# A change to a kernel

A Trainium2 kernel in raw Bass. Each change is traced through the code before it is run; then its result is given, and at the end why.

## The inputs

From the reference program:

~~~python
D_MODEL = 1024
BATCH = 1
SEQ = 1024
DEPTH = 1
CHUNK = 64
N_META = 16
D_MIX = D_MODEL
D_A = D_MIX // 2
HEAD_A = 64
H_A = D_A // HEAD_A
LORA_W = 64
LORA_A = 64
LORA_G = 128
DECAY_SCALE = math.exp(-0.5)
GN_EPS_A = 64e-5
D_B = D_MIX - D_A
H_B = 4
HEAD_B = D_B // H_B
ROPE_BASE = 10000.0
GN_EPS_B = 1e-5
P_A = 3 * D_A + LORA_W + LORA_A + LORA_G
P_B = 4 * D_B
P_IN = P_A + P_B
N_GROUPS = 4
EXPERTS_PER_GROUP = 8
N_EXPERTS = N_GROUPS * EXPERTS_PER_GROUP
TOP_K = 2
D_EXPERT = 512
MOE_BLOCK = 128
NORM_EPS = 1e-6
kernel_name = 'hybrid_rwkv7_retention_hmoe'
_drawn_inputs = setup_inputs
def setup_inputs(seed: int = 0) -> dict:
    key = jax.random.key(seed)
    ks = iter(jax.random.split(key, 32))
    f32 = jnp.float32
    nrm = lambda shape, scale: jax.random.normal(next(ks), shape, f32) * scale
    D = D_MODEL
    return {
        'x': nrm((BATCH, SEQ, D), 1.0),
        'meta_tokens': nrm((N_META, D), 1.0),
        'norm_mix': 1.0 + nrm((DEPTH, D), 0.02),
        'w_in': nrm((DEPTH, D, P_IN), D ** -0.5),
        'shift_mu': jax.random.uniform(next(ks), (DEPTH, P_A), f32, 0.1, 0.9),
        'decay_w0': jax.random.uniform(next(ks), (DEPTH, D_A), f32, -3.0, 3.0),
        'decay_up': nrm((DEPTH, LORA_W, D_A), 0.5 * LORA_W ** -0.5),
        'iclr_a0': nrm((DEPTH, D_A), 0.5),
        'iclr_up': nrm((DEPTH, LORA_A, D_A), 0.5 * LORA_A ** -0.5),
        'gate_up': nrm((DEPTH, LORA_G, D_A), LORA_G ** -0.5),
        'k_k': 0.85 + nrm((DEPTH, D_A), 0.05),
        'k_a': 1.0 + nrm((DEPTH, D_A), 0.05),
        'r_k': nrm((DEPTH, D_A), 0.1),
        'ln_w_a': 1.0 + nrm((DEPTH, D_A), 0.02),
        'ln_b_a': nrm((DEPTH, D_A), 0.02),
        'gn_w_b': 1.0 + nrm((DEPTH, D_B), 0.02),
        'w_out': nrm((DEPTH, D_MIX, D), D_MIX ** -0.5),
        'norm_ffn': 1.0 + nrm((DEPTH, D), 0.02),
        'router_group_w': nrm((DEPTH, D, N_GROUPS), D ** -0.5),
        'router_group_b': nrm((DEPTH, N_GROUPS), 0.01),
        'router_expert_w': nrm((DEPTH, D, N_EXPERTS), D ** -0.5),
        'router_expert_b': nrm((DEPTH, N_EXPERTS), 0.01),
        'moe_w_gate': nrm((DEPTH, N_EXPERTS, D, D_EXPERT), D ** -0.5),
        'moe_w_up': nrm((DEPTH, N_EXPERTS, D, D_EXPERT), D ** -0.5),
        'moe_w_down': nrm((DEPTH, N_EXPERTS, D_EXPERT, D), D_EXPERT ** -0.5),
        'norm_final': 1.0 + nrm((D,), 0.02),
    }
def setup_inputs(seed=0):
    import zlib
    import numpy as np
    out = dict(_drawn_inputs(seed))
    spreads = {}
    factors = {'k_k': 12.132,
     'ln_w_a': 11.381,
     'ln_b_a': 12.337,
     'gn_w_b': 9.553,
     'router_group_b': 19.445,
     'router_expert_b': 21.707,
     'norm_final': 7.85,
     'norm_ffn': 3.857}
    for name, (base, spread) in spreads.items():
        noise = np.random.default_rng([zlib.crc32(name.encode()), seed]).standard_normal(out[name].shape)
        drawn = base * np.exp(spread * noise) if base else spread * noise
        out[name] = __import__('jax').numpy.asarray(drawn.astype(out[name].dtype))
    for name, factor in factors.items():
        out[name] = (out[name] * factor).astype(out[name].dtype)
    return out
~~~

## The kernel

This version passes the check below. Parts that the changes do not touch are left out, as marked.

~~~python
from contextlib import ExitStack
import math
import numpy as np
import concourse.bass as bass
from concourse import mybir
F32, F32R, I32 = mybir.dt.float32, mybir.dt.float32r, mybir.dt.int32
ACT = mybir.ActivationFunctionType
ALU = mybir.AluOpType
X = mybir.AxisListType.X
P = 128
D = 1024
KD = D // P
SEQ = 1024
N_META = 16
NT = SEQ // P + 1
NTX = SEQ // P
TOK = N_META + SEQ
ROWS = NT * P
C = 64
# ... lines 20 to 23 left out
N_GROUPS, PER_GROUP, NE = 4, 8, 32
NR = N_GROUPS + NE
DE = 512
KE = DE // P
DECAY = math.exp(-0.5)
EXTRA = (2 * SEQ - 1) // P
NBLK = NE + EXTRA
# ... lines 31 to 45 left out
    one = lambda at: np.arange(at, at + P)
# ... lines 47 to 117 left out
def fills():
# ... lines 119 to 127 left out
    return {name: i for i, name in enumerate(order)}
FILL = fills()
# ... lines 130 to 135 stand in the diff
        def sem(name):
            if name not in sems:
# ... lines 138 to 144 stand in the diff
            return stack.enter_context(nc.sbuf_tensor(name, shape, dt))
        scr = lambda name, shape, dt=F32: nc.dram_tensor(name, shape, dt, kind="Internal").ap()
# ... lines 147 to 149 left out
        h2_dram = scr("h2_rows", (SEQ, D))
        u2_dram = scr("u2_rows", (SEQ, D))
        y_dram = scr("y_slots", (NBLK * P, D))
        ps = top.enter_context(nc.psum_tensor("ps", [P, 8, 512], F32))
# ... lines 154 to 161 left out
        def two_names(stack, name, shape, dt, other, other_shape, other_dt=F32):
            at = -(-nc.sbuf_base // 32) * 32
            first = tile(stack, name, shape, dt)
            assert nc.sbuf_base == at + 4 * math.prod(shape[1:])
            return first, nc.alloc_sbuf_tensor_at(other, other_shape, other_dt, offset=at)
# ... lines 167 to 169 left out
        slot_row, count = tile(top, "slot_row", [P, NBLK], I32), tile(top, "count", [P, NE])
        route_consts = tile(top, "route_consts", [P, NROUTE])
        def route_cst(name):
            a, b = ROUTE_AT[name]
            return route_consts[:, a:b]
        slots, weight = tile(top, "slots", [P, 2, NTX], I32), tile(top, "weight", [P, 2, NTX])
        extra = tile(top, "extra", [1, 1 + EXTRA], I32)
        gap = -nc.sbuf_base % 512
# ... lines 178 to 184 stand in the diff
ZEROS_FROM = 4
def project(nc, d, env):
    sem, tile, ps, ident, consts, half, cst = (env[k] for k in ("sem", "tile", "ps", "ident", "consts", "half", "cst"))
    two_names, fm_dram, tm_dram, tm_meta_dram, decay = (env[k] for k in ("two_names", "fm_dram", "tm_dram", "tm_meta_dram", "decay"))
    y_dram = env["y_dram"]
    with ExitStack() as s:
# ... lines 191 to 235 left out
        h_in = [tm[:, 0, :]] + [ap[:, 0:D] for ap in (k, tw, ta, cum, e_neg, kk, k2, b)]
# ... lines 237 to 264 left out
        with nc.Block() as block:
# ... lines 266 to 408 left out
                def high(t):
                    w = N_META if t == 0 else P
                    b_ = 3 + 2 * (t % 2)
                    act.wait_ge(sem("u_turned"), t + 1)
                    act.activation(u_hi[:, :, tile_cols(t)].rearrange("p (a k) t -> p a k t", a=2),
                                   ps[:, b_:b_ + 2, 0:4 * w].rearrange("p a (k t) -> p a k t", k=4),
                                   ACT.Copy).then_inc(sem("u_hi_ready"), 1)
# ... lines 416 to 647 left out
                def norm(t):
                    w = N_META if t == 0 else P
                    dve.wait_ge(sem("rstd_ready"), t + 1)
                    if t == 0:
                        dve.wait_ge(sem("gain_loaded"), 16)
                    if t >= 4:
                        dve.wait_ge(sem("u_turned"), t - 3)
                    dve.scalar_tensor_tensor(u[t % 4][0:w, :], h_in[t][0:w, :], stat[0:w, 2, t:t + 1], gain[0:w, :],
                                             ALU.mult, ALU.mult).then_inc(sem("u_ready"), 1)
# ... lines 657 to 662 left out
                def low(n):
                    dve.wait_ge(sem("w_hi_ready"), n + 1)
                    dve.tensor_tensor(w_lo[n % 3][:], w_raw[n % 3][:], w_hi[n % 3][:].bitcast(F32), ALU.subtract
                                      ).then_inc(sem("w_lo_ready"), 1)
# ... lines 667 to 874 left out
                dve.wait_ge(sem("consts_loaded"), 16)
# ... lines 876 to 954 left out
            def _(pe):
# ... lines 956 to 1093 left out
                pe.wait_ge(sem("consts_loaded"), 16)
# ... lines 1095 to 1129 left out
                            turn_block(("rv", i - 1), rv[(i - 1) % 2])
# ... lines 1131 to 1136 stand in the diff
        env[k] for k in ("fm_dram", "tm_dram", "tm_meta_dram", "h2_dram", "u2_dram", "y_dram", "half", "logits", "decay"))
# ... lines 1138 to 1143 stand in the diff
            if nc.sbuf_base <= first_at < nc.sbuf_base + 4 * math.prod(shape):
                tile(s, "first_features", [P, (first_at - nc.sbuf_base) // 4 + 4 * len(FM_NAMES) * P + 12 * N_META])
            return tile(s, name, [P, *shape], dt)
# ... lines 1147 to 1149 left out
        assert NTX % 2 == 0 and nc.sbuf_base == weights_at + 2 * 4 * KD * DE
        v_even, gate_bonus, r_even = sb("v_even", DA), sb("gate_bonus", 2, DA), sb("r_even", 4, P)
        w_hi = tile(s, "w_out_hi", [P, KD, D], F32R)
        w_lo, w_raw = env["two_names"](s, "w_out_lo", [P, KD, D], F32R, "w_out_raw", [P, KD, D])
        assert nc.sbuf_base <= first_at
        router_w = sb("router_w", KD, NR)
        gain, router_b, ffn_gain = sb("norm_ffn_rows", D), sb("router_b", NR), sb("ffn_gain", KD)
        h_in, h2, u2, h2_t = sb("h_res", D), sb("h2", D), sb("u2", D), sb("h2_t", KD, P)
        a_hi, a_lo, b_hi, b_lo = (sb(n, 4, P, dt=F32R) for n in ("a_hi", "a_lo", "b_hi", "b_lo"))
        ld_t, ld, lo, rb_t, rk_t, l2, inv, y = (sb(n, DA) for n in ("ld_t", "ld", "lo", "rb_t", "rk_t", "l2", "inv", "y"))
        l8, rz_t, q_m, x_m, x_t, x2_t, x_p, scratch = l2, l2, ak_t, ld_t, ld, l4_t, lo, sb("scratch", DA)
        y_sq = ret_sq = crossed = memory_d = scratch
        z0, m_t = sb("z0", 2, DA), sb("m_t", 2, DA // 2)
# ... lines 1163 to 1167 left out
        both, load = [sb(f"both{i}", NE) for i in range(2)], [sb(f"load{i}", NE) for i in range(2)]
        e_log, pick, top = sb("t_log", NE), sb("t_pick", NE), sb("route_top", 4)
        is_slot, in_slot = [sb(f"is_slot{j}", P) for j in range(2)], [sb(f"in_slot{j}", NE) for j in range(2)]
        slot_sum = sb("slot_sum", NE)
        (m_ld_t, m_ld, m_ak_t, m_l2, m_l2_t, m_l4, m_l4_t, m_l8) = (h2[0:N_META, i * P:(i + 1) * P] for i in range(8))
        m_inv, m_q, m_w = u2[0:N_META, 0:P], u2[0:N_META, P:P + DA], h_in[0:N_META, 0:DA]
        def feat(t, name):
            i = FM_NAMES.index(name) * 4
            rows = r_even[:] if name == "r" and t % 2 == 0 else fm1[:, i:i + 4, :]
            return rows.rearrange("p q t -> p (q t)")
        def toks(t, name):
            i = TM_NAMES.index(name) - TM_NAMES.index("gate")
            if i >= 0:
                return gate_bonus[:, i, :]
            return v_even[:] if name == "v" and t % 2 == 0 else tm[:, TM_NAMES.index(name), :]
# ... lines 1183 to 1202 left out
        with nc.Block() as block:
            @block.sync
            def _(sp):
                def load_fm(t, first, last):
                    cols = slice(N_META + (t - 1) * P, N_META + t * P)
# ... lines 1208 to 1210 left out
                def load_tm(t, first, last):
                    a, b = TM_NAMES.index(first), TM_NAMES.index(last) + 1
                    rows = gate_bonus[:].rearrange("p a c -> p (a c)") if first == "gate" else tm[:, a:b, :].rearrange("p a c -> p (a c)")
# ... lines 1214 to 1217 left out
                def store_h2(n):
                    sp.wait_ge(sem("h2_ready"), 2 * n)
                    sp.dma_start(h2_dram[(n - 1) * P:n * P, :], h2[:]).then_inc(sem("h2_stored"), 16)
                def store_u2(n):
                    sp.wait_ge(sem("u2_ready"), n)
                    sp.dma_start(u2_dram[(n - 1) * P:n * P, :], u2[:]).then_inc(sem("u2_stored"), 16)
# ... lines 1224 to 1267 left out
                        sp.dma_start(first_raw[i][:, k, :], d[name][0][:, k, :]).then_inc(sem("first_weights_loaded"), 16)
                        sp.wait_ge(sem("first_weights_loaded"), 16 * (4 * i + q + 1))
# ... lines 1270 to 1290 left out
                    sp.wait_ge(sem("n_m_done"), t)
# ... lines 1292 to 1299 stand in the diff
            @block.gpsimd
            def _(pool):
# ... lines 1302 to 1311 left out
                for k in range(4):
                    pool.wait_ge(sem("w_out_hi_ready"), k + 1)
                    pool.tensor_tensor(w_lo[:, k, :], w_raw[:, k, :], w_hi[:, k, :].bitcast(F32), ALU.subtract).then_inc(sem("w_out_lo_ready_a"), 1)
                for t in range(2, NT):
                    rstd_a(t - 1)
                    rstd_b(t)
# ... lines 1318 to 1323 stand in the diff
                    act.wait_ge(sem(after), count)
                    act.activation(dst, src, ACT.Copy).then_inc(sem(done), 1)
# ... lines 1326 to 1331 left out
                def mean_square(n):
                    act.wait_ge(sem("h2_ready"), 2 * n)
                    if n > 1:
                        act.wait_ge(sem("u2_stored"), 16 * (n - 1))
                    act.activation(u2[:], h2[:], ACT.Square, scale=D ** -0.5, accum_out=stat[:, 7, 2:3]).then_inc(sem("h2_mean_square"), 1)
# ... lines 1337 to 1390 left out
                act.wait_ge(sem("consts_loaded"), 16)
                for t in range(1, NT):
                    body(t)
# ... lines 1394 to 1399 stand in the diff
                    dve.tensor_tensor(dst, a, b, op).then_inc(sem(done), 1)
# ... lines 1401 to 1435 left out
                def a_variance(n):
# ... lines 1437 to 1441 left out
                    dve.tensor_reduce(stat[:, 1, :], heads(y_sq[:]), X, ALU.add).then_inc(sem("a_sum_sq"), 1)
# ... lines 1443 to 1454 stand in the diff
                    tt(a_lo[:].rearrange("p k t -> p (k t)"), ps[:, 7, :], a_hi[:].rearrange("p k t -> p (k t)").bitcast(F32), ALU.subtract, "a_lo_ready")
                def low_b(t, bank):
                    dve.wait_ge(sem("b_hi_ready"), t)
                    tt(b_lo[:].rearrange("p k t -> p (k t)"), ps[:, bank, :], b_hi[:].rearrange("p k t -> p (k t)").bitcast(F32), ALU.subtract, "b_lo_ready")
# ... lines 1459 to 1472 stand in the diff
                def norm(n):
                    dve.wait_ge(sem("h2_ready"), 2 * n)
                    dve.wait_ge(sem("rstd_h"), n)
                    dve.wait_ge(sem("router_loaded"), 16 * 6)
                    dve.scalar_tensor_tensor(u2[:], h2[:], stat[:, 7, 1:2], gain[:], ALU.mult, ALU.mult).then_inc(sem("u2_ready"), 1)
                def scaled_router():
                    dve.wait_ge(sem("router_loaded"), 16 * 6)
                    tt(router_w[:], router_w[:], ffn_gain[:].unsqueeze(2).to_broadcast([P, KD, NR]), ALU.mult, "router_scaled")
                def logits_of(n):
                    dve.wait_ge(sem("router_done"), n)
                    dve.wait_ge(sem("rstd_h"), n)
                    dve.scalar_tensor_tensor(logits[:, n - 1, :], ps[:, 6, 0:NR], stat[:, 7, 1:2], router_b[:], ALU.mult, ALU.add
                                             ).then_inc(sem("logits_ready"), 1)
# ... lines 1486 to 1495 left out
                def choose_group(n):
                    dve.wait_ge(sem("logits_ready"), n)
                    group = pick[:, 0:N_GROUPS]
                    first_of_max(group, top[:, 1:2], logits[:, n - 1, 0:N_GROUPS], route_cst("group_prio"), group)
                    step(dve.tensor_scalar(group, group, BIG, -BIG, ALU.mult, ALU.add))
                    step(dve.tensor_tensor(heads(e_log[:], N_GROUPS), heads(logits[:, n - 1, N_GROUPS:NR], N_GROUPS),
                                           group.unsqueeze(2).to_broadcast([P, N_GROUPS, PER_GROUP]), ALU.add))
# ... lines 1503 to 1524 left out
                def rows(n, bank=6):
                    dve.wait_ge(sem("rows_done"), n)
                    step(dve.tensor_tensor(slot_sum[:], slot_sum[:], ps[:, bank, 128:128 + NE], ALU.add))
# ... lines 1528 to 1694 left out
                dve.wait_ge(sem("consts_loaded"), 16)
# ... lines 1696 to 1699 left out
                    body(t)
# ... lines 1701 to 1728 stand in the diff
                def turn4(bank, src):
                    for j in range(4):
                        tr = pe.transpose(ps[:, bank, j * P:(j + 1) * P], src[:, j * P:(j + 1) * P], ident)
                    return tr
# ... lines 1733 to 1813 left out
                def m_state():
                    pe.wait_ge(sem("m_copies_ready"), M_COPIES["w"])
                    for h in range(HA):
                        a, q, f = h % 2, h // 2, slice(h * C, (h + 1) * C)
                        out_ = ps[a * C:(a + 1) * C, 7, q * C:(q + 1) * C]
# ... lines 1819 to 1829 stand in the diff
                    if n == 1:
# ... lines 1831 to 1837 left out
                def turn_y(n):
# ... lines 1839 to 1841 left out
                    turn4(7, y).then_inc(sem("y_turned"), 1)
                def rwkv_rows_0(n):
                    if n == 1:
                        pe.wait_ge(sem("w_out_lo_ready_a"), 4)
# ... lines 1846 to 1872 stand in the diff
                        mm = pe.matmul(ps[:, bank, 128:128 + NE], is_slot[j][:], in_slot[j][:], start=(j == 0), stop=(j == 1))
                    mm.then_inc(sem("rows_done"), 1)
# ... lines 1875 to 2030 left out
                        pe.wait_ge(sem("logits_ready"), n)
# ... lines 2032 to 2052 left out
                    mm.then_inc(sem("y1_done"), 1)
                pe.wait_ge(sem("consts_loaded"), 16)
# ... lines 2055 to 2071 stand in the diff
    h2_dram, u2_dram, y_dram, half, logits = (env[k] for k in ("h2_dram", "u2_dram", "y_dram", "half", "logits"))
    hot, e_max, r_of, slot_row, count = (env[k] for k in ("hot", "e_max", "r_of", "slot_row", "count"))
    NTR = NT - 1
    with ExitStack() as outer:
        slots, weight, extra, rows_at = (env[k] for k in ("slots", "weight", "extra", "weights_at"))
        assert nc.sbuf_base == rows_at
        first_lo = [tile(outer, f"{n}_lo0", [P, KD, DE], F32R) for n in ("gate", "up")]
        (gate_lo, gate_raw), (up_lo, up_raw) = (
            zip((first_lo[i], env["first_raw"][i]), two_names(outer, f"{n}_lo1", [P, KD, DE], F32R, f"{n}_raw1", [P, KD, DE]))
            for i, n in enumerate(("gate", "up")))
        down_lo, down_raw = zip(*(two_names(outer, f"down_lo{b}", [P, KE, D], F32R, f"down_raw{b}", [P, KE, D]) for b in range(2)))
        wg_v = d["moe_w_gate"]
        wu_v = d["moe_w_up"]
        wd_v = d["moe_w_down"]
        def one(view, e):
            return (view[e:e + 1] if isinstance(e, int) else view[bass.ds(e, 1)]).rearrange("a p k n -> p (a k) n")
        with ExitStack() as s:
            def sb(name, *shape):
                return tile(s, name, [P, *shape])
            h_at = -(-nc.sbuf_base // 32) * 32
            gate_hi, up_hi = tile(s, "gate_hi", [P, KD, DE], F32R), tile(s, "up_hi", [P, KD, DE], F32R)
            down_hi = tile(s, "down_hi", [P, KE, D], F32R)
            assert NTR * D <= 2 * KD * DE and KE * D <= KD * DE
            h_in = nc.alloc_sbuf_tensor_at("h_last", [P, NTR, D], F32, offset=rows_at)
# ... lines 2096 to 2103 stand in the diff
            act_t, hid = sb("act_t", DE), sb("hid", DE)
            y_out = [sb(f"y_out{b}", D) for b in range(2)]
            more_row = tile(s, "more_row", [P, 1], I32)
# ... lines 2107 to 2135 left out
            def is_first(e):
                return isinstance(e, int) and e == 0
# ... lines 2138 to 2148 stand in the diff
                    def gate_up(e, b):
                        sp.wait_ge(sem("gate_done"), e - 1)
                        sp.dma_start(gate_raw[b][:], one(wg_v, e)).then_inc(sem(f"w_gate_loaded{b}"), 16)
                        sp.wait_ge(sem("up_done"), e - 1)
                        sp.dma_start(up_raw[b][:], one(wu_v, e)).then_inc(sem(f"w_up_loaded{b}"), 16)
                    def down(e, b):
                        sp.wait_ge(sem("down_done"), e - 1)
                        sp.dma_start(down_raw[b][:], one(wd_v, e)).then_inc(sem(f"w_down_loaded{b}"), 16)
# ... lines 2157 to 2167 left out
                        sp.wait_ge(sem("up_done"), n + NE - 1)
# ... lines 2169 to 2175 left out
                    sp.wait_ge(sem("up_done"), NE - 1)
# ... lines 2177 to 2184 left out
                    sp.sem_inc(sem("more_over"), 1)
                    sp.wait_ge(sem("out_stored"), 16 * NTR)
                @block.gpsimd
                def _(pool):
                    def bring_x(e):
                        if e >= 2:
                            pool.wait_ge(sem("x_turned"), e - 1)
                        pool.indirect_dma_start(x_rows[e % 2][:], None, u2_dram, bass.IndirectOffsetOnAxis(ap=slot_row[:, e:e + 1], axis=0)
                                                ).then_inc(sem(f"x_rows_loaded{e % 2}"), 16)
                    def low(name, e):
                        raw, lo, hi, cut = matrices[name]
                        if name == "down" and e == NE - 1:
                            hi = down_hi_last
# ... lines 2198 to 2206 stand in the diff
                        low("up", e)
# ... lines 2208 to 2212 left out
                    def more(n):
                        pool.wait_ge(sem("x_rows_loaded1"), 16 * NE // 2)
# ... lines 2215 to 2249 left out
                def _(act):
                    def high(name, e, b):
                        raw, lo, hi, cut = matrices[name]
                        if not is_first(e):
                            act.wait_ge(sem(f"{name}_done"), e)
                        act.activation(hi[:], raw[b][:], ACT.Copy).then_inc(sem(f"{name}_hi_ready"), 1)
                    def turned_x(e):
                        act.wait_ge(sem("x_turned"), e + 1)
                        act.activation(x_hi[:], ps[:, 4:6, :].rearrange("p a (k t) -> p (a k) t", t=P), ACT.Copy
                                       ).then_inc(sem("x_hi_ready"), 1)
                    def gated(e):
                        act.wait_ge(sem("gate_done"), e + 1)
# ... lines 2262 to 2273 left out
                    def body(e, b, n, first, last):
# ... lines 2275 to 2282 left out
                        if not last:
                            act.wait_ge(sem(f"w_gate_loaded{1 - b}"), 16 * (n + b + 1))
                            high("gate", e + 1, 1 - b)
# ... lines 2286 to 2296 stand in the diff
                    act.activation(e_ratio[:], e_gap[:], ACT.Exp).then_inc(sem("e_ratio_ready"), 1)
                    run_pairs(act, body, NE)
                    act.wait_ge(sem("w_down_loaded1"), 16 * (NE // 2))
                    act.activation(down_hi_last[:], down_raw[1][:], ACT.Copy).then_inc(sem("down_hi_ready"), 1)
# ... lines 2301 to 2303 left out
                    for c in range(2):
                        cols = slice(c * 512, (c + 1) * 512)
                        act.wait_ge(sem("down_done" if c else "last_half_done"), NE if c else 1)
                        act.activation(y_out[1][:, cols], ps[:, c, :], ACT.Copy).then_inc(sem("y_evacuated" if c else "last_half_out"), 1)
# ... lines 2308 to 2333 left out
                def _(dve):
                    def low(name, e, b, whole=False):
                        raw, lo, hi, cut = matrices[name]
                        cut = None if whole else cut
                        if name == "down" and isinstance(e, int) and e == NE - 1:
                            hi = down_hi_last
# ... lines 2340 to 2342 left out
                    def turned_x(e):
                        dve.wait_ge(sem("x_hi_ready"), e + 1)
                        dve.tensor_tensor(x_lo[:], ps[:, 4:6, :].rearrange("p a (k t) -> p (a k) t", t=P), x_hi[:].bitcast(F32),
                                          ALU.subtract).then_inc(sem("x_lo_ready"), 1)
# ... lines 2347 to 2357 left out
                        dve.wait_ge(sem("up_done"), e + 1)
# ... lines 2359 to 2376 left out
                    def tt(dst, a, b, op):
                        step(dve.tensor_tensor(dst, a, b, op))
# ... lines 2379 to 2400 left out
                        step(dve.tensor_tensor_scan(more_end[:], cst("ones")[:, 0:NE], more_blocks[:], 0.0, ALU.mult, ALU.add))
# ... lines 2402 to 2512 left out
                def _(pe):
                    def turn_x(e, b):
                        if not is_first(e):
                            pe.wait_ge(sem("x_hi_ready"), e)
                            pe.wait_ge(sem("x_lo_ready"), e)
# ... lines 2518 to 2561 stand in the diff
                    def extra_rows():
                        pe.wait_ge(sem("extra_entries_ready"), 1)
                        for i in range(2 * NTR):
# ... lines 2565 to 2581 stand in the diff
                    pe.wait_ge(sem("x_rows_loaded0"), 16)
                    turn_x(0, 0)
                    run_pairs(pe, body, NE)
                    def more(n):
# ... lines 2586 to 2595 stand in the diff
          'router_expert_w', 'router_expert_b', 'moe_w_gate', 'moe_w_up', 'moe_w_down', 'norm_final']
# ... lines 2597 to 2626 left out
~~~

## The check

Each version is built for the chip and then run in the instruction-level simulator with its race detector on. The run must end, and the outputs must be finite and agree with the reference within bounds. A version can fail by a data race, a semaphore race, a deadlock, NaN or inf, wrong values, a read of memory that it has not written, or a refusal by the build. The simulator fills memory that was never written with NaN and refuses most reads of bytes that still belong to an earlier tile.

## Change 1, to the kernel above

~~~diff
--- before.py
+++ after.py
@@ -130,6 +130,8 @@
 META_TURNS = [(name, q) for q in range(4) for name in ("bh", "kh", "v")]
 META_TURNS += [("kd", p, a) for p in range(2) for a in range(2)] + [("rv", i) for i in range(4)]
 META_NO = {name: i for i, name in enumerate(META_TURNS)}
+KEPT = ("consts_loaded", "x_rows_loaded0", "x_rows_loaded1", "w_gate_loaded1", "w_up_loaded1")
+MATRIX = 4 * KD * DE
 def layer(nc, d, out):
     with ExitStack() as top:
         sems = {}
@@ -138,7 +140,7 @@
                 sems[name] = nc.alloc_semaphore(name=name)
             return sems[name]
         def free_sems():
-            names = [n for n in sems if n != "consts_loaded"]
+            names = [n for n in sems if n not in KEPT]
             nc.clear_and_free_semaphores([sems.pop(n) for n in names])
             nc.all_engine_barrier()
         def tile(stack, name, shape, dt=F32):
@@ -178,7 +180,11 @@
         if gap:
             tile(top, "up_to_the_line", [P, gap // 4])
         weights_at = nc.sbuf_base
-        first_raw = [nc.alloc_sbuf_tensor_at(f"{n}_raw0", [P, KD, DE], F32, offset=weights_at + i * 4 * KD * DE) for i, n in enumerate(("gate", "up"))]
+        first_raw = [nc.alloc_sbuf_tensor_at(f"{n}_raw0", [P, KD, DE], F32, offset=weights_at + i * MATRIX) for i, n in enumerate(("gate", "up"))]
+        second_raw = [nc.alloc_sbuf_tensor_at(f"second_{n}_raw", [P, KD, DE], F32, offset=weights_at + (2 + i) * MATRIX) for i, n in enumerate(("gate", "up"))]
+        first_gate_lo = nc.alloc_sbuf_tensor_at("first_gate_lo", [P, KD, DE], F32R, offset=weights_at)
+        first_gate_hi = nc.alloc_sbuf_tensor_at("first_gate_hi", [P, KD, DE], F32R, offset=weights_at + 6 * MATRIX)
+        first_x = [nc.alloc_sbuf_tensor_at(f"first_x{b}", [P, D], F32, offset=weights_at + 9 * MATRIX + b * 4 * D) for b in range(2)]
         mix(nc, d, locals())
         free_sems()
         dispatch_and_experts(nc, d, out, locals())
@@ -1131,6 +1137,9 @@
                 pe.wait_ge(sem("zr_done"), UNIT_NO[NB - 1, 2] + 1 - N_SH)
                 turn_block(("rv", 3), rv[1])
     return first_at, fm1, m_fm
+LAST_HALF = 1
+COUNT_BANK, ROWS_BANK = 2, 3
+GATE_CUT, DOWN_CUT = 6, 3
 def mix(nc, d, env):
     sem, tile, ps, ident, cst = (env[k] for k in ("sem", "tile", "ps", "ident", "cst"))
     fm_dram, tm_dram, tm_meta_dram, h2_dram, u2_dram, y_dram, half, logits, decay = (
@@ -1138,6 +1147,7 @@
     hot, e_max, r_of, slot_row, count, route_consts, route_cst = (
         env[k] for k in ("hot", "e_max", "r_of", "slot_row", "count", "route_consts", "route_cst"))
     weights_at, first_raw, first_at, fm1, m_fm = (env[k] for k in ("weights_at", "first_raw", "first_at", "fm1", "m_fm"))
+    second_raw, first_gate_lo, first_gate_hi, first_x = (env[k] for k in ("second_raw", "first_gate_lo", "first_gate_hi", "first_x"))
     BIG = 1e30
     with ExitStack() as s:
         def sb(name, *shape, dt=F32):
@@ -1292,8 +1302,10 @@
                 sp.wait_ge(sem("mixed_b_ready"), NTX)
                 first_weights(0, "moe_w_gate")
                 first_weights(1, "moe_w_up")
-                store_h2(NTX)
-                store_u2(NTX)
+                sp.wait_ge(sem("proj1_done"), NTX)
+                sp.wait_ge(sem("proj0_done"), NTX)
+                sp.dma_start(second_raw[0][:], d["moe_w_gate"][1]).then_inc(sem("w_gate_loaded1"), 16)
+                sp.dma_start(second_raw[1][:], d["moe_w_up"][1]).then_inc(sem("w_up_loaded1"), 16)
                 sp.wait_ge(sem("h2_stored"), 16 * NTX)
                 sp.wait_ge(sem("u2_stored"), 16 * NTX)
                 sp.wait_ge(sem("route_consts_loaded"), 16)
@@ -1318,6 +1330,15 @@
                     rstd_h(t - 1)
                 rstd_a(NTX)
                 rstd_h(NTX)
+                pool.wait_ge(sem("first_gate_hi_ready"), 1)
+                pool.tensor_tensor(first_gate_lo[:, GATE_CUT:, :], first_raw[0][:, GATE_CUT:, :], first_gate_hi[:, GATE_CUT:, :].bitcast(F32),
+                                   ALU.subtract).then_inc(sem("first_gate_lo2_ready"), 1)
+                pool.wait_ge(sem("u2_stored"), 16 * NTX)
+                pool.wait_ge(sem("slot_row_ready"), 1)
+                for b in range(2):
+                    pool.indirect_dma_start(first_x[b][:], None, u2_dram, bass.IndirectOffsetOnAxis(ap=slot_row[:, b:b + 1], axis=0)
+                                            ).then_inc(sem(f"x_rows_loaded{b}"), 16)
+                pool.wait_ge(sem("first_gate_lo2_ready"), 1)
             @block.scalar
             def _(act):
                 def copy(dst, src, after, count, done):
@@ -1394,6 +1415,15 @@
                 mixed_rows_a(NTX)
                 h2_rows(NTX)
                 mean_square(NTX)
+                act.dma_start(h2_dram[(NTX - 1) * P:NTX * P, :], h2[:]).then_inc(sem("h2_stored"), 16)
+                act.wait_ge(sem("first_weights_loaded"), 16 * 4)
+                act.wait_ge(sem("proj1_done"), NTX)
+                act.wait_ge(sem("logits_ready"), NTX)
+                act.activation(first_gate_hi[:, GATE_CUT:, :], first_raw[0][:, GATE_CUT:, :], ACT.Copy).then_inc(sem("first_gate_hi_ready"), 1)
+                act.wait_ge(sem("u2_ready"), NTX)
+                act.dma_start(u2_dram[(NTX - 1) * P:NTX * P, :], u2[:]).then_inc(sem("u2_stored"), 16)
+                act.activation(first_gate_hi[:, 0:GATE_CUT, :], first_raw[0][:, 0:GATE_CUT, :], ACT.Copy).then_inc(sem("first_gate_hi_ready"), 1)
+                act.wait_ge(sem("first_gate_hi_ready"), 2)
             @block.vector
             def _(dve):
                 def tt(dst, a, b, op, done):
@@ -1443,12 +1473,12 @@
                     dve.wait_ge(sem("a_sum_sq"), n)
                     dve.tensor_scalar(stat[:, 1, :], stat[:, 1, :], 1.0 / HEAD_A, 64e-5, ALU.mult, ALU.add).then_inc(sem("var_a"), 1)
                 def a_gate(n):
+                    dve.wait_ge(sem("tm_gate_loaded"), 16 * n)
+                    tt(y[:], y[:], toks(n, "gate"), ALU.mult, "a_gated")
                     dve.wait_ge(sem("rstd_a"), n)
+                    dve.wait_ge(sem("a_gated"), n)
                     tt(heads(y[:]), heads(y[:]), per_head(stat[:, 2, :]), ALU.mult, "a_normed")
                     dve.wait_ge(sem("a_normed"), n)
-                    dve.wait_ge(sem("tm_gate_loaded"), 16 * n)
-                    tt(y[:], y[:], toks(n, "gate"), ALU.mult, "a_gated")
-                    dve.wait_ge(sem("a_gated"), n)
                     tt(y[:], y[:], toks(n, "bonus"), ALU.add, "mixed_a_ready")
                 def low_a(n):
                     dve.wait_ge(sem("a_hi_ready"), n)
@@ -1459,14 +1489,14 @@
                 def w_low(k):
                     dve.wait_ge(sem("w_out_hi_ready"), k + 1)
                     tt(w_lo[:, k, :], w_raw[:, k, :], w_hi[:, k, :].bitcast(F32), ALU.subtract, "w_out_lo_ready_b")
-                def residual(n, c):
+                def residual(n, c, bank=None):
                     cols = slice(c * 512, (c + 1) * 512)
                     if c == 0:
                         dve.wait_ge(sem("h_res_loaded"), 16 * n)
                         if n > 1:
                             dve.wait_ge(sem("h2_stored"), 16 * (n - 1))
                     dve.wait_ge(sem(f"proj{c}_done"), n)
-                    tt(h2[:, cols], h_in[:, cols], ps[:, 6 + c, :], ALU.add, "h2_ready")
+                    tt(h2[:, cols], h_in[:, cols], ps[:, 6 + c if bank is None else bank, :], ALU.add, "h2_ready")
                 def h_variance(n):
                     dve.wait_ge(sem("h2_mean_square"), n)
                     dve.tensor_scalar(stat[:, 7, 0:1], stat[:, 7, 2:3], 1e-6, None, ALU.add).then_inc(sem("var_h"), 1)
@@ -1701,28 +1731,28 @@
                 a_mean(NTX)
                 a_centre(NTX)
                 a_variance(NTX)
-                choose_group(NTX - 1)
                 a_gate(NTX)
                 low_a(NTX)
+                choose_group(NTX - 1)
                 choose_first(NTX - 1)
                 choose_second(NTX - 1)
                 residual(NTX, 0)
-                rows(NTX - 2, 0)
+                residual(NTX, 1, LAST_HALF)
+                rows(NTX - 2, ROWS_BANK)
                 ranks(NTX - 1, 0)
                 entries(NTX - 1)
-                rows(NTX - 1, 0)
-                residual(NTX, 1)
                 h_variance(NTX)
-                norm(NTX)
                 logits_of(NTX)
                 choose_group(NTX)
                 choose_first(NTX)
                 choose_second(NTX)
+                norm(NTX)
+                rows(NTX - 1, ROWS_BANK)
                 ranks(NTX, 0)
                 entries(NTX)
-                rows(NTX, 0)
-                dve.tensor_copy(slot_row[:, 0:NE], slot_sum[:]).then_inc(sem("slot_row_ready"), 1)
-                dve.tensor_copy(count[:], ps[:, 0, 192:192 + NE]).then_inc(sem("slot_row_ready"), 1)
+                dve.wait_ge(sem("rows_done"), NTX)
+                dve.tensor_tensor(slot_row[:, 0:NE], slot_sum[:], ps[:, ROWS_BANK, 128:128 + NE], ALU.add).then_inc(sem("slot_row_ready"), 1)
+                dve.tensor_copy(count[:], ps[:, COUNT_BANK, 192:192 + NE]).then_inc(sem("slot_row_ready"), 1)
                 dve.wait_ge(sem("slot_row_ready"), 2)
             @block.tensor
             def _(pe):
@@ -1819,11 +1849,11 @@
                         pe.matmul(out_, m_toks("bh")[:, f], m_w[:, f], start=True, stop=False)
                         mm = pe.matmul(out_, m_toks("kh")[:, f], m_toks("v")[:, f], start=False, stop=True)
                     mm.then_inc(sem("m_products_done"), 1)
-                def project(c, hi, lo, at_, first, last):
+                def project(c, hi, lo, at_, first, last, bank=None):
                     cols = slice(c * 512, (c + 1) * 512)
                     for k_ in range(4):
                         for i, (rows, w) in enumerate(((hi, w_hi), (lo, w_hi), (hi, w_lo))):
-                            mm = pe.matmul(ps[:, 6 + c, :], rows[:, k_, :], w[:, at_ + k_, cols],
+                            mm = pe.matmul(ps[:, 6 + c if bank is None else bank, :], rows[:, k_, :], w[:, at_ + k_, cols],
                                            start=(first and k_ == 0 and i == 0), stop=(last and k_ == 3 and i == 2))
                     return mm
                 def ret_rows_0(n):
@@ -1846,27 +1876,33 @@
                     pe.wait_ge(sem("a_hi_ready"), n)
                     pe.wait_ge(sem("a_lo_ready"), n)
                     project(0, a_hi, a_lo, 0, False, True).then_inc(sem("proj0_done"), 1)
-                def ret_rows_1(n):
-                    project(1, b_hi, b_lo, 4, True, False)
-                def rwkv_rows_1(n):
-                    project(1, a_hi, a_lo, 0, False, True).then_inc(sem("proj1_done"), 1)
+                def ret_rows_1(n, bank=None):
+                    project(1, b_hi, b_lo, 4, True, False, bank)
+                def rwkv_rows_1(n, bank=None):
+                    project(1, a_hi, a_lo, 0, False, True, bank).then_inc(sem("proj1_done"), 1)
+                def turn_h2_0(n):
+                    pe.wait_ge(sem("h2_ready"), 2 * n - 1)
+                    turn4(6, h2[:, 0:512]).then_inc(sem("h2_turned0"), 1)
+                def turn_h2_1(n):
+                    pe.wait_ge(sem("h2_ready"), 2 * n)
+                    turn4(7, h2[:, 512:D]).then_inc(sem("h2_turned1"), 1)
                 def turn_h2(n):
-                    pe.wait_ge(sem("h2_ready"), 2 * n)
-                    turn4(6, h2[:, 0:512]).then_inc(sem("h2_turned0"), 1)
-                    turn4(7, h2[:, 512:D]).then_inc(sem("h2_turned1"), 1)
+                    turn_h2_0(n)
+                    turn_h2_1(n)
                 def route(n):
                     pe.wait_ge(sem("router_scaled"), 1)
                     pe.wait_ge(sem("h2_t0_ready"), n)
-                    pe.wait_ge(sem("h2_t1_ready"), n)
                     for k_ in range(KD):
+                        if k_ == 4:
+                            pe.wait_ge(sem("h2_t1_ready"), n)
                         mm = pe.matmul(ps[:, 6, 0:NR], h2_t[:, k_, :], router_w[:, k_, :], start=(k_ == 0), stop=(k_ == KD - 1))
                     mm.then_inc(sem("router_done"), 1)
                 def rank(n, bank=6):
                     pe.wait_ge(sem("chosen"), n)
-                    if n == NTX:
-                        pe.matmul(ps[:, bank, 192:192 + NE], route_cst("ones"), load[n % 2][:], start=True, stop=True)
                     pe.matmul(ps[:, bank, 64:64 + NE], route_cst("before"), both[n % 2][:], start=True, stop=False)
                     pe.matmul(ps[:, bank, 64:64 + NE], route_cst("ones"), load[(n - 1) % 2][:], start=False, stop=True).then_inc(sem("rank_done"), 1)
+                    if n == NTX:
+                        pe.matmul(ps[:, COUNT_BANK, 192:192 + NE], route_cst("ones"), load[n % 2][:], start=True, stop=True)
                 def rows_of(n, bank=6):
                     pe.wait_ge(sem("entries_ready"), 4 * n)
                     for j in range(2):
@@ -2055,17 +2091,18 @@
                 for t in range(1, NT):
                     body(t)
                 ret_rows_0(NTX)
+                ret_rows_1(NTX, LAST_HALF)
                 turn_y(NTX)
                 rwkv_rows_0(NTX)
+                rwkv_rows_1(NTX, LAST_HALF)
+                turn_h2_0(NTX)
+                rows_of(NTX - 2, ROWS_BANK)
                 rank(NTX - 1, 0)
-                rows_of(NTX - 2, 0)
-                ret_rows_1(NTX)
-                rows_of(NTX - 1, 0)
-                rwkv_rows_1(NTX)
-                turn_h2(NTX)
+                turn_h2_1(NTX)
                 route(NTX)
+                rows_of(NTX - 1, ROWS_BANK)
                 rank(NTX, 0)
-                rows_of(NTX, 0)
+                rows_of(NTX, ROWS_BANK)
 def dispatch_and_experts(nc, d, out, env):
     sem, tile, ps, ident = (env[k] for k in ("sem", "tile", "ps", "ident"))
     two_names, cst = env["two_names"], env["route_cst"]
@@ -2096,8 +2133,9 @@
             y_lower = nc.alloc_sbuf_tensor_at("y_lower", [P, NTR, D], F32, offset=rows_at + 8 * KD * DE)
             y_upper = nc.alloc_sbuf_tensor_at("y_upper", [P, NTR, D], F32, offset=h_at + 4 * KD * DE)
             down_hi_last = nc.alloc_sbuf_tensor_at("down_hi_last", [P, KE, D], F32R, offset=h_at)
-            matrices = {"gate": (gate_raw, gate_lo, gate_hi, 6), "up": (up_raw, up_lo, up_hi, 6),
-                        "down": (down_raw, down_lo, down_hi, 3)}
+            matrices = {"gate": (gate_raw, gate_lo, gate_hi, GATE_CUT), "up": (up_raw, up_lo, up_hi, GATE_CUT),
+                        "down": (down_raw, down_lo, down_hi, DOWN_CUT)}
+            assert h_at == rows_at + 6 * MATRIX and nc.sbuf_base == rows_at + 9 * MATRIX
             x_rows = [sb(f"x_rows{b}", D) for b in range(2)]
             x_hi, x_lo = (tile(s, n, [P, KD, P], F32R) for n in ("x_hi", "x_lo"))
             hid_hi, hid_lo = (tile(s, n, [P, KE, P], F32R) for n in ("hid_hi", "hid_lo"))
@@ -2138,11 +2176,10 @@
             with nc.Block() as block:
                 @block.sync
                 def _(sp):
-                    sp.sem_inc(sem("w_gate_loaded0"), 16)
                     sp.sem_inc(sem("w_up_loaded0"), 16)
+                    sp.sem_inc(sem("gate_hi_ready"), 1)
+                    sp.sem_inc(sem("gate_lo2_ready"), 1)
                     sp.wait_ge(sem("x_rows_loaded0"), 16)
-                    sp.dma_start(gate_raw[1][:], one(wg_v, 1)).then_inc(sem("w_gate_loaded1"), 16)
-                    sp.dma_start(up_raw[1][:], one(wu_v, 1)).then_inc(sem("w_up_loaded1"), 16)
                     for b in range(2):
                         sp.dma_start(down_raw[b][:], one(wd_v, b)).then_inc(sem(f"w_down_loaded{b}"), 16)
                     sp.dma_start(gain[:], d["norm_final"].partition_broadcast(P)).then_inc(sem("last_gain_loaded"), 16)
@@ -2198,9 +2235,6 @@
                         pool.wait_ge(sem(f"{name}_hi_ready"), e + 1)
                         pool.tensor_tensor(lo[e % 2][:, cut:, :], raw[e % 2][:, cut:, :], hi[:, cut:, :].bitcast(F32),
                                            ALU.subtract).then_inc(sem(f"{name}_lo2_ready"), 1)
-                    bring_x(0)
-                    bring_x(1)
-                    low("gate", 0)
                     for e in range(NE):
                         if e + 2 < NE:
                             bring_x(e + 2)
@@ -2286,11 +2320,9 @@
                             turned_x(e + 1)
                             act.wait_ge(sem(f"w_up_loaded{1 - b}"), 16 * (n + b + 1))
                             high("up", e + 1, 1 - b)
-                    act.wait_ge(sem("w_gate_loaded0"), 16)
-                    high("gate", 0, 0)
-                    turned_x(0)
                     act.wait_ge(sem("w_up_loaded0"), 16)
                     high("up", 0, 0)
+                    turned_x(0)
                     act.wait_ge(sem("g_exp_in"), 1)
                     act.activation(g_exp[:], g_exp[:], ACT.Exp).then_inc(sem("g_exp_ready"), 1)
                     act.wait_ge(sem("e_gap_ready"), 1)
@@ -2518,44 +2550,50 @@
                         for k in range(KD):
                             mm = pe.transpose(ps[:, 4 + k // 4, (k % 4) * P:(k % 4 + 1) * P], x_rows[b][:, k * P:(k + 1) * P], ident)
                         mm.then_inc(sem("x_turned"), 1)
-                    def product(bank, a_hi, a_lo, hi, lo, ks, cols=slice(None)):
+                    def product(bank, a_hi, a_lo, hi, lo, ks, cols=slice(None), rest=None):
                         for k in range(ks):
+                            if rest and k == rest[0]:
+                                rest[1]()
                             for i, (a, w) in enumerate(((a_hi, hi), (a_hi, lo), (a_lo, hi))):
                                 mm = pe.matmul(ps[:, bank, :], a[:, k, :], w[:, k, cols],
                                                start=(k == 0 and i == 0), stop=(k == ks - 1 and i == 2))
                         return mm
-                    def gate(e, b):
+                    def gate(e, b, whole=False):
                         pe.wait_ge(sem("x_hi_ready"), e + 1)
                         pe.wait_ge(sem("x_lo_ready"), e + 1)
                         pe.wait_ge(sem("gate_hi_ready"), e + 1)
                         pe.wait_ge(sem("gate_lo_ready"), e + 1)
                         if not is_first(e):
                             pe.wait_ge(sem("hid_half"), e)
-                        product(0, x_hi, x_lo, gate_hi, gate_lo[b], KD).then_inc(sem("gate_done"), 1)
-                    def up(e, b):
+                        rest = None if whole else (GATE_CUT, lambda: pe.wait_ge(sem("gate_lo2_ready"), e + 1))
+                        product(0, x_hi, x_lo, gate_hi, gate_lo[b], KD, rest=rest).then_inc(sem("gate_done"), 1)
+                    def up(e, b, whole=False):
                         pe.wait_ge(sem("up_hi_ready"), e + 1)
                         pe.wait_ge(sem("up_lo_ready"), e + 1)
                         if not is_first(e):
                             pe.wait_ge(sem("hid_ready"), e)
-                        product(1, x_hi, x_lo, up_hi, up_lo[b], KD).then_inc(sem("up_done"), 1)
+                        rest = None if whole else (GATE_CUT, lambda: pe.wait_ge(sem("up_lo2_ready"), e + 1))
+                        product(1, x_hi, x_lo, up_hi, up_lo[b], KD, rest=rest).then_inc(sem("up_done"), 1)
                     def turn_hid(e):
                         pe.wait_ge(sem("hid_ready"), e + 1)
                         for k in range(KE):
                             mm = pe.transpose(ps[:, 2, k * P:(k + 1) * P], hid[:, k * P:(k + 1) * P], ident)
                         mm.then_inc(sem("hid_turned"), 1)
                     def last_down(e, b):
-                        for name in ("hid_hi", "hid_lo", "down_hi", "down_lo", "down_lo2"):
+                        for name in ("hid_hi", "hid_lo", "down_hi", "down_lo"):
                             pe.wait_ge(sem(f"{name}_ready"), e + 1)
-                        product(0, x_hi, x_lo, down_hi_last, down_lo[b], KE, slice(0, 512)).then_inc(sem("last_half_done"), 1)
+                        rest = (DOWN_CUT, lambda: pe.wait_ge(sem("down_lo2_ready"), e + 1))
+                        product(0, x_hi, x_lo, down_hi_last, down_lo[b], KE, slice(0, 512), rest).then_inc(sem("last_half_done"), 1)
                         product(1, x_hi, x_lo, down_hi_last, down_lo[b], KE, slice(512, D)).then_inc(sem("down_done"), 1)
-                    def down(e, b, between=None):
+                    def down(e, b, between=None, whole=False):
                         pe.wait_ge(sem("hid_hi_ready"), e + 1)
                         pe.wait_ge(sem("hid_lo_ready"), e + 1)
                         pe.wait_ge(sem("down_hi_ready"), e + 1)
                         pe.wait_ge(sem("down_lo_ready"), e + 1)
                         if not is_first(e):
                             pe.wait_ge(sem("y_evacuated"), e)
-                        product(6, hid_hi, hid_lo, down_hi, down_lo[b], KE, slice(0, 512))
+                        rest = None if whole else (DOWN_CUT, lambda: pe.wait_ge(sem("down_lo2_ready"), e + 1))
+                        product(6, hid_hi, hid_lo, down_hi, down_lo[b], KE, slice(0, 512), rest)
                         if between:
                             between()
                         product(7, hid_hi, hid_lo, down_hi, down_lo[b], KE, slice(512, D)).then_inc(sem("down_done"), 1)
@@ -2565,17 +2603,14 @@
                             mm = pe.matmul(ps[:, 3, 0:EXTRA], is_slot[:, i, :], in_extra[:, i, :], start=(i == 0), stop=(i == 2 * NTR - 1))
                         mm.then_inc(sem("extra_rows_done"), 1)
                     def body(e, b, n, first, last):
-                        pe.wait_ge(sem("gate_lo2_ready"), e + 1)
                         gate(e, b)
                         if not first:
                             turn_hid(e - 1)
-                        pe.wait_ge(sem("up_lo2_ready"), e + 1)
                         up(e, b)
                         if not last:
                             pe.wait_ge(sem(f"x_rows_loaded{1 - b}"), 16 * (n + 1 + b))
                             turn_x(e + 1, 1 - b)
                         if not first:
-                            pe.wait_ge(sem("down_lo2_ready"), e)
                             down(e - 1, 1 - b, (lambda: turn_hid(e)) if last else None)
                         if last:
                             last_down(e, b)
@@ -2586,10 +2621,10 @@
                         e = n + (NE - 1)
                         pe.wait_ge(sem("more_x_loaded"), n * 16)
                         turn_x(e, 0)
-                        gate(e, 0)
-                        up(e, 0)
+                        gate(e, 0, whole=True)
+                        up(e, 0, whole=True)
                         turn_hid(e)
-                        down(e, 0)
+                        down(e, 0, whole=True)
                     over_extra(pe, more, extra_rows)
 _NAMES = ['x', 'meta_tokens', 'norm_mix', 'w_in', 'shift_mu', 'decay_w0', 'decay_up', 'iclr_a0', 'iclr_up', 'gate_up',
           'k_k', 'k_a', 'r_k', 'ln_w_a', 'ln_b_a', 'gn_w_b', 'w_out', 'norm_ffn', 'router_group_w', 'router_group_b',
~~~

### Trace

1. Hunks in order.
- KEPT spares five semaphores from `free_sems`; MATRIX = 4·8·512 = 16384 bytes.
- New fixed-address names: `second_raw` at +2 and +3 MATRIX, `first_gate_lo` at +0, `first_gate_hi` at +6, `first_x` at +9.
- Constants LAST_HALF=1, COUNT_BANK=2, ROWS_BANK=3, GATE_CUT=6, DOWN_CUT=3.
- `mix` sync: the last h2/u2 stores leave; expert 1's gate and up loads arrive.
- `mix` gpsimd: low part of gate rows 6 and 7, then two gathers.
- `mix` scalar: the last stores and `first_gate_hi` in two pieces.
- `mix` vector: `a_gate` reordered, `residual` takes a bank, tail reordered.
- `mix` tensor: last half product in bank 1, split h2 turns, `rank` count in bank 2, rows in bank 3.
- Experts sync: preset of `w_gate_loaded0` removed, presets of `gate_hi_ready` and `gate_lo2_ready` added, two loads removed.
- Experts gpsimd and scalar: prologues shortened. Experts tensor: `lo2` waits move inside `product`.

2. Do the addresses match? In the experts, `gate_lo0` and `up_lo0` take +0 and +1 MATRIX, gate 1 takes +2, up 1 takes +3, and the down pair +4 and +5. The new assert puts `h_at` at +6 and `x_rows` at +9. Rows of `x_rows` are 4096 bytes, as in `first_x`. The names coincide byte for byte, with writers in `mix`.

3. Can expert 1's load overwrite live `mix` data? From +32768: `v_even` 2048, `gate_bonus` 4096, `r_even` 2048, then `w_out_hi` from +40960. The load covers up to +65536. It waits for `proj1_done` and `proj0_done` at 8. TensorE matmuls complete in order, so `w_hi` reads are over; `a_hi` depends on the bonus add, so `gate_bonus` is read. Closed by those two waits.

4. `first_gate_hi` covers +98304 to +114688. Rows 6 and 7 are +110592 to +114688 and wait for `logits_ready` 8. If nothing is inserted, `w_out_lo` ends at +106496, `router_w` (1152) at +107648, and the gain rows run to +111744. `norm(NTX)` reads `gain[:]` and now stands after `logits_of(NTX)`. The scalar copy would then overwrite gain bytes +110592 to +111744 with no order against that read. Whether the `first_features` padding falls before gain depends on `first_at`, whose value is left out. This is a possible data race, not a settled one.

5. Do the last stores mix increments? `residual(8, 0)` waits for `h2_stored` 112, and the scalar store is issued only after `h2_ready` 16. `mean_square(8)` waits for `u2_stored` 112 before the last u2 store exists. Seven sync stores and one scalar store therefore never overlap in the count.

6. PSUM in the tail. `rows_of(7)` in bank 3 waits for `entries_ready` 28, which follows `rows(6, 3)` on the vector queue. `rows_of(8)` waits for 32, after `rows(7, 3)`. The count matmul in bank 2 precedes the `rows_done` 8 matmul, and VectorE waits for 8 before reading. `turn_h2_0` overwrites bank 6 after `h2_ready` 15, when the residual has read it; `residual(8, 1)` reads bank 1. Earlier users of banks 1 to 3 are left out.

7. `a_gate`: y·gate·rstd + bonus equals the former product. `a_gated` n is waited before the second multiply and `a_normed` n before the add. The earlier y² read is in left-out lines.

8. Experts, semaphore `w_gate_loaded0`. Before the change sync added 16 at once (`sp.sem_inc(sem("w_gate_loaded0"), 16)`) to stand for expert 0. That line is deleted, and so is the prologue's `act.wait_ge(sem("w_gate_loaded0"), 16)`. Are there other waits that count it? The scalar body has `act.wait_ge(sem(f"w_gate_loaded{1 - b}"), 16 * (n + b + 1))`, and the diff leaves it.

9. What is n? The tensor body waits `x_rows_loaded{1 - b}` for `16 * (n + 1 + b)`. With `bring_x(0)` and `bring_x(2)` on semaphore 0, expert 2 needs 32 at e=1, b=1, so n=0 for the first pair. The closing wait `w_down_loaded1`, `16 * (NE // 2)`, confirms absolute counts per pair.

10. Run it by hand.
- e=0, b=0, n=0: scalar waits `w_gate_loaded1` for 16. The `mix` load gives 16 and KEPT preserves it. It passes.
- e=1, b=1, n=0: scalar waits `w_gate_loaded0` for 16·2 = 32. `gate_up(2, 0)` gives 16 after `gate_done` 1. The preset is absent, so the value is 16.
- The next increment is `gate_up(4, 0)`, which waits `gate_done` for 3. The third gate product is `gate(2, 0)`, which waits `gate_hi_ready` for 3.
- `gate_hi_ready` is 1 from sync plus 1 from `high("gate", 1, 1)`, so 2. The third comes from `high("gate", 2, 0)`, behind the wait for 32.

The cycle closes: scalar waits for a load, the load for a product, the product for scalar. `w_gate_loaded0` is not in KEPT and nothing in `mix` increments it.

11. Could it be compensated? `first_weights` increments `first_weights_loaded`, another name. `w_up_loaded0` uses the same formula and keeps its preset of 16, which shows what the gate one lacks. The sync lines left out are unchanged by the diff, and they matched the old count with the preset.

12. Remaining places. `gate_hi_ready` preset 1 is ordered before scalar's next increment through `gate_done` 1. `gate_lo2_ready` likewise: `low` for expert 1 follows `gate_hi_ready` 2. The `rest` waits precede k=6 and k=3 reads. `x_rows_loaded0` keeps its 16, so sync and TensorE start.

13. Weighing: the missing 16 stops ScalarE at expert 1 on every schedule. The overlap with the gain rows in `mix` would be met earlier, but it rests on an unseen `first_at`. The forecast is a hang in the expert loop, with a data race as the second possibility.

Verdict before the run: it deadlocks (chance of passing: 4 in 100).

### Result

The version failed with a data race.

~~~text
RaceCondition: Single-core race (core 0)
READ(norm_ffn_rows) without proper synchronization with prior op WRITE(first_gate_hi_4700) which is Activation instruction #428, but this READ is only synchronized with Activation instructions through #426.
Prior Instruction I-5340 : ACT Activation wait:S[logits_ready]>=8 out=[dt.float32r@first_gate_hi_4700_set+3072:[[4096, 128], [1, 1024]]] in=[dt.float32@gate_raw0_4695_set+3072:[[4096, 128], [1, 1024]], 0, 1, 0] func=ActivationFunctionType.Copy  update:S[first_gate_hi_ready]++1
Current Instruction I-6735 : DVE TensorScalarPtr wait:S[router_loaded]>=96 out=[dt.float32@u2_set:[[1024, 128], [1, 1024]]] in=[dt.float32@h2_set:[[1024, 128], [1, 1024]], dt.float32@mix_stat_set+57:[[80, 128], [1, 1]], dt.float32@norm_ffn_rows_set:[[1024, 128], [1, 1024]]] op0=AluOpType.mult reverse0=False op1=AluOpType.mult reverse1=False apply_transpose=False is_tensor_scalar_addr=False is_scalar_tensor_tensor=True is_tensor_tensor_scan=False negate_second_output=False  update:S[u2_ready]++1
~~~

## Why change 1 failed

Another version passed the same check. Against the failing version (the hunks that bear on the fault; 3 others are left out):

~~~diff
--- before.py
+++ after.py
@@ -1162,10 +1162,11 @@
         w_hi = tile(s, "w_out_hi", [P, KD, D], F32R)
         w_lo, w_raw = env["two_names"](s, "w_out_lo", [P, KD, D], F32R, "w_out_raw", [P, KD, D])
         assert nc.sbuf_base <= first_at
+        a_hi, a_lo, b_hi, b_lo = (sb(n, 4, P, dt=F32R) for n in ("a_hi", "a_lo", "b_hi", "b_lo"))
+        assert nc.sbuf_base == weights_at + 7 * MATRIX
         router_w = sb("router_w", KD, NR)
         gain, router_b, ffn_gain = sb("norm_ffn_rows", D), sb("router_b", NR), sb("ffn_gain", KD)
         h_in, h2, u2, h2_t = sb("h_res", D), sb("h2", D), sb("u2", D), sb("h2_t", KD, P)
-        a_hi, a_lo, b_hi, b_lo = (sb(n, 4, P, dt=F32R) for n in ("a_hi", "a_lo", "b_hi", "b_lo"))
         ld_t, ld, lo, rb_t, rk_t, l2, inv, y = (sb(n, DA) for n in ("ld_t", "ld", "lo", "rb_t", "rk_t", "l2", "inv", "y"))
         l8, rz_t, q_m, x_m, x_t, x2_t, x_p, scratch = l2, l2, ak_t, ld_t, ld, l4_t, lo, sb("scratch", DA)
         y_sq = ret_sq = crossed = memory_d = scratch
@@ -1418,11 +1419,10 @@
                 act.dma_start(h2_dram[(NTX - 1) * P:NTX * P, :], h2[:]).then_inc(sem("h2_stored"), 16)
                 act.wait_ge(sem("first_weights_loaded"), 16 * 4)
                 act.wait_ge(sem("proj1_done"), NTX)
-                act.wait_ge(sem("logits_ready"), NTX)
                 act.activation(first_gate_hi[:, GATE_CUT:, :], first_raw[0][:, GATE_CUT:, :], ACT.Copy).then_inc(sem("first_gate_hi_ready"), 1)
+                act.activation(first_gate_hi[:, 0:GATE_CUT, :], first_raw[0][:, 0:GATE_CUT, :], ACT.Copy).then_inc(sem("first_gate_hi_ready"), 1)
                 act.wait_ge(sem("u2_ready"), NTX)
                 act.dma_start(u2_dram[(NTX - 1) * P:NTX * P, :], u2[:]).then_inc(sem("u2_stored"), 16)
-                act.activation(first_gate_hi[:, 0:GATE_CUT, :], first_raw[0][:, 0:GATE_CUT, :], ACT.Copy).then_inc(sem("first_gate_hi_ready"), 1)
                 act.wait_ge(sem("first_gate_hi_ready"), 2)
             @block.vector
             def _(dve):
@@ -2176,6 +2179,7 @@
             with nc.Block() as block:
                 @block.sync
                 def _(sp):
+                    sp.sem_inc(sem("w_gate_loaded0"), 16)
                     sp.sem_inc(sem("w_up_loaded0"), 16)
                     sp.sem_inc(sem("gate_hi_ready"), 1)
                     sp.sem_inc(sem("gate_lo2_ready"), 1)
~~~

The message pairs ScalarE's copy into `first_gate_hi[:, GATE_CUT:, :]` (I-5340) with VectorE's read of `gain[:]` in `norm(NTX)` (I-6735).

`first_gate_hi` starts at `weights_at + 6 * MATRIX`, +98304. Its rows 6 and 7 cover +110592 to +114688. `norm_ffn_rows` lies at +107648 to +111744, so 1152 bytes overlap, gain elements 736 to 1023.

The copy waits for `logits_ready` 8. The change put `norm(NTX)` after `logits_of(NTX)` and the choosing, so that count no longer covers the norm. Its own waits, `h2_ready`, `rstd_h` and `router_loaded`, do not follow the copy.

In the old kernel `norm(NTX)` stood before `logits_of(NTX)`, and no such copy existed in `mix`.

The repair is a cure. It puts `a_hi` to `b_lo`, 8192 bytes, at +106496 to +114688, with gain above them. The assert `weights_at + 7 * MATRIX` fixes this. The bytes under the copy are then projection operands, released by `proj1_done`, and the `logits_ready` wait can go.

The deciding rule is in the message: the read must be synchronised with the prior write. The Trainium skill's architecture overview says engines run independently unless a semaphore joins them. A chip would be harmed: the copy may replace gain values before norm uses them.

The trace in hindsight. Step 4 had the right addresses and the missing order, then left it as "a possible data race, not a settled one". Step 13 ranked it below the hang, although `mix` runs first. The printed tile order gives +107648 without padding, and a `logits_ready` wait on that copy suggests that bytes read late in the tail, such as the gain, `router_b` or `h_res` rows, lay under it. The message confirms the overlap.

Step 2 is right about the addresses but stops too early: "The names coincide byte for byte" was taken as enough. `x_rows = [sb(f"x_rows{b}", D) for b in range(2)]` and the new `gate_hi` tile are fresh names that expert 0 reads, while `mix` wrote `first_x` and `first_gate_hi`. Under the stated check that is likely refused, and before the hang at expert 1; not run.

The hang of steps 8 to 10 holds on recount: 16 present, 32 awaited. The passing version does not have it, since it restores `sp.sem_inc(sem("w_gate_loaded0"), 16)`. No run reached that hang.

To carry over. When a fixed-address prefetch is laid over live tiles and the same change reorders the tail, list every tile under its byte range and check that the prefetch's wait follows each one's last reader in the new order. Rank an overlap in an earlier phase ahead of a later hang.
